# A change to a kernel

A Trainium2 kernel in raw Bass. Each change is traced through the code before it is run; then its result is given, and at the end why.

## The inputs

From the reference program:

~~~python
D_MODEL = 1024
BATCH = 1
SEQ = 512
DEPTH = 1
DEC_BATCH = 1
DEC_SEQ = 64
PAST_LEN = 512
CHUNK = 64
WINDOW = 128
WIN_CHUNKS = WINDOW // CHUNK
ATTN_HEADS = 8
ATTN_KV_HEADS = 2
ATTN_GROUP = ATTN_HEADS // ATTN_KV_HEADS
ATTN_HEAD_DIM = 64
RET_HEADS = 4
RET_KEY_DIM = 128
RET_VALUE_DIM = 256
RET_ROPE_BASE = 10000.0
FFN_HIDDEN = ((8 * D_MODEL + 3 * 256 - 1) // (3 * 256)) * 256
PLE_DIM = 256
NORM_EPS = 1e-6
GN_EPS = 1e-5
IN_SIZES = (ATTN_HEADS * ATTN_HEAD_DIM, ATTN_KV_HEADS * ATTN_HEAD_DIM, ATTN_KV_HEADS * ATTN_HEAD_DIM,
            RET_HEADS * RET_KEY_DIM, RET_HEADS * RET_KEY_DIM, RET_HEADS * RET_VALUE_DIM,
            RET_HEADS * RET_VALUE_DIM, D_MODEL, D_MODEL)
D_IN = sum(IN_SIZES)
kernel_name = 'swa_sink_retention_hybrid_stream_step'
_drawn_inputs = setup_inputs
def setup_inputs(seed: int = 0) -> dict:
    key = jax.random.key(seed)
    ks = jax.random.split(key, 24)
    f32 = jnp.float32
    n_win = min(WINDOW, PAST_LEN)
    def nrm(k, shape, scale):
        return jax.random.normal(k, shape, f32) * scale
    def gain(k):
        return 1.0 + nrm(k, (DEPTH, D_MODEL), 0.01)
    return {
        'x_prompt': nrm(ks[0], (BATCH, SEQ, D_MODEL), 1.0),
        'x_sample': nrm(ks[1], (DEC_BATCH, DEC_SEQ, D_MODEL), 1.0),
        'p_prompt': nrm(ks[2], (DEPTH, BATCH, SEQ, PLE_DIM), 1.0),
        'p_sample': nrm(ks[3], (DEPTH, DEC_BATCH, DEC_SEQ, PLE_DIM), 1.0),
        'cache_attn_k': nrm(ks[4], (DEPTH, DEC_BATCH, n_win, ATTN_KV_HEADS, ATTN_HEAD_DIM), 1.0),
        'cache_attn_v': nrm(ks[5], (DEPTH, DEC_BATCH, n_win, ATTN_KV_HEADS, ATTN_HEAD_DIM), 1.0),
        'state_ret': nrm(ks[6], (DEPTH, DEC_BATCH, RET_HEADS, RET_KEY_DIM, RET_VALUE_DIM), 0.5),
        'g_mix_pre': gain(ks[7]),
        'w_in': nrm(ks[8], (DEPTH, D_MODEL, D_IN), D_MODEL ** -0.5),
        'attn_sinks': nrm(ks[9], (DEPTH, ATTN_HEADS), 1.0),
        'w_branch_attn': nrm(ks[10], (DEPTH, ATTN_HEADS * ATTN_HEAD_DIM, D_MODEL), (ATTN_HEADS * ATTN_HEAD_DIM) ** -0.5),
        'w_branch_ret': nrm(ks[11], (DEPTH, RET_HEADS * RET_VALUE_DIM, D_MODEL), (RET_HEADS * RET_VALUE_DIM) ** -0.5),
        'w_out': nrm(ks[12], (DEPTH, D_MODEL, D_MODEL), D_MODEL ** -0.5),
        'g_mix_post': gain(ks[13]),
        'g_ffn_pre': gain(ks[14]),
        'w_ffn_gate': nrm(ks[15], (DEPTH, D_MODEL, FFN_HIDDEN), D_MODEL ** -0.5),
        'w_ffn_up': nrm(ks[16], (DEPTH, D_MODEL, FFN_HIDDEN), D_MODEL ** -0.5),
        'w_ffn_down': nrm(ks[17], (DEPTH, FFN_HIDDEN, D_MODEL), FFN_HIDDEN ** -0.5),
        'g_ffn_post': gain(ks[18]),
        'w_ple_proj': nrm(ks[19], (DEPTH, PLE_DIM, D_MODEL), PLE_DIM ** -0.5),
        'w_ple_gate': nrm(ks[20], (DEPTH, D_MODEL, D_MODEL), D_MODEL ** -0.5),
    }
def setup_inputs(seed=0):
    import zlib
    import numpy as np
    out = dict(_drawn_inputs(seed))
    spreads = {}
    factors = {'g_mix_pre': 3.462,
     'attn_sinks': 8.0,
     'g_mix_post': 6.909,
     'g_ffn_pre': 7.156,
     'g_ffn_post': 8.0}
    for name, (base, spread) in spreads.items():
        noise = np.random.default_rng([zlib.crc32(name.encode()), seed]).standard_normal(out[name].shape)
        drawn = base * np.exp(spread * noise) if base else spread * noise
        out[name] = __import__('jax').numpy.asarray(drawn.astype(out[name].dtype))
    for name, factor in factors.items():
        out[name] = (out[name] * factor).astype(out[name].dtype)
    return out
~~~

## The kernel

This version passes the check below. Parts that the changes do not touch are left out, as marked.

~~~python
from contextlib import ExitStack
import numpy as np
import concourse.bass as bass
from concourse import mybir
F32 = mybir.dt.float32
F32R = mybir.dt.float32r
ALU = mybir.AluOpType
ACT = mybir.ActivationFunctionType
P = 128
D = 1024
SEQ, DEC = 512, 64
ROWS = SEQ + DEC
HALF = ROWS // 2
PADROWS = ROWS + 64
RT = PADROWS // P
KD = D // P
HEADS, KV, HD = 8, 2, 64
GROUP = HEADS // KV
KW = 2 * P
RH, RK, RV = 4, 128, 256
EV = RV // P
FFN = 2816
FT = FFN // P
# ... lines 24 to 41 left out
U_MRG, J_MRG = U_GATE + 8, J_GATE + 8
# ... lines 43 to 71 left out
    late = np.arange(P)[:, None] >= 64
# ... lines 73 to 83 left out
def unit(base, step=0, i=0):
# ... lines 85 to 87 left out
def wait(eng, sem, value):
    if not (isinstance(value, int) and value <= 0):
        eng.wait_ge(sem, value)
# ... lines 91 to 107 left out
def block_size(b):
    if b == 0:
        return P, P, KW, {1: P}
# ... lines 111 to 117 stand in the diff
PRODUCTS = 7
PLE_FIRST = 6
# ... lines 120 to 132 stand in the diff
    def both(kind, cs):
        return [(kind, c, h) for c in cs for h in range(2)]
    def split(kind, cs):
        return [(kind, c, h) for h in range(2) for c in cs]
    order = both("out", range(4)) + split("out", range(4, KD)) + both("ple", range(PLE_FIRST))
# ... lines 138 to 153 stand in the diff
def last_event(u):
    return EVENT[u] if u[0] == "prod" else EVENT[u + (1,)]
# ... lines 156 to 162 stand in the diff
def weight_places():
    quarter, made, freed = {}, {}, {}
    reader = [0] * 8
    q = 0
    for n, u in enumerate(use_order()):
# ... lines 168 to 174 stand in the diff
        q += q % size
        quarter[u] = q % 8
# ... lines 177 to 181 left out
QUARTER, MADE, FREED = weight_places()
def raw_places():
    place, count, freed, added = {}, {}, {}, {}
    before = [None] * 4
# ... lines 186 to 188 left out
    for u in use_order():
        if u[0] == "prod" and u[2] > 1 or u[0] == "gate" and u[1] >= 4:
            continue
        s = r % 4
        loads[s] += 1
# ... lines 194 to 200 stand in the diff
RAW, LOADS, RAW_FREED, RAW_ADDED = raw_places()
def bank_turns():
    bank, turn = {}, {}
    used = [0] * 6
# ... lines 205 to 214 stand in the diff
                b = FFN_BANK[e[1:]]
            elif e[0] == "ple" and e[1] >= PLE_FIRST:
                b = 4 + e[2]
        bank[e], turn[e] = b, used[b]
        used[b] += 1
# ... lines 220 to 226 stand in the diff
LAST = 2 * KD - 1
LAST_PARTS = ((0, 2), (2, 3))
Y_BEFORE = [sum(Y_DMA[n % 4:n:4]) for n in range(2 * KD)]
Y_SENT = [sum(Y_DMA[q::4]) for q in range(4)]
S_STEP = {PS1: 0, PS2: 1, PS3: 2, PS4: 3}
def encoder_layer(nc, x_p, x_s, p_p, p_s, cache_k, cache_v, state_in, g_mix_pre, w_in, sinks_in,
                  w_ba, w_br, w_out, g_mix_post, g_ffn_pre, w_fg, w_fu, w_fd, g_ffn_post, w_pp, w_pg,
                  table_in, scratch, y_p, y_s, k_p, v_p, r_p, k_s, v_s, r_s):
    with ExitStack() as ctx:
        base = (nc.sbuf_base + 63) // 64 * 64
        cursor = [base]
        def place(name, shape, dt=F32, at=None):
            size = int(np.prod(shape[1:])) * 4
            if at is None:
                at = cursor[0]
                cursor[0] += (size + 31) // 32 * 32
            assert at + size <= nc.sbuf_usable_end, (name, at + size, nc.sbuf_usable_end)
            return nc.alloc_sbuf_tensor_at(name, shape, dt, offset=at)
        def sem(name):
            return ctx.enter_context(nc.semaphore(name))
# ... lines 247 to 260 left out
        ta = place("ta", [P, ROWS])
        tb = place("tb", [P, ROWS])
# ... lines 263 to 272 left out
        a_at, b_at, c_at, d_at = (cursor[0] + n * slab for n in range(4))
# ... lines 274 to 326 left out
        yh = place("yh", [P, KD, ROWS], F32R, at=c_at)
        ml = place("ml", [P, KD, ROWS], F32R, at=e_at)
        yl = place("yl", [P, KD, ROWS], F32R, at=d_at)
# ... lines 330 to 336 stand in the diff
        fl = place("fl", [P, f_tiles, ROWS], F32R, at=fl_at)
        t_low_part = place("t_low_part", [P, 2, KD // 2, HALF], at=fh_at + PLAIN * ROWS * 4)
        t_high_part = place("t_high_part", [P, 2, KD // 2, HALF], at=fl_at + PLAIN * ROWS * 4)
# ... lines 340 to 354 left out
        wd = place("wd", [P, KD, ROWS], at=b_at)
# ... lines 356 to 362 left out
        s_sum = place("s_sum", [P, 4, QUART], at=ph_at)
        cursor[0] = base + P * 4
        sqacc = place("sqacc", [P, ROWS])
        sq_out = place("sq_out", [P, 2, HALF])
# ... lines 367 to 374 stand in the diff
        small = ctx.enter_context(nc.psum_tensor("small", [P, 2048], F32))
# ... lines 376 to 385 left out
        hi_ready, lo_ready, unit_done = sem("hi_ready"), sem("lo_ready"), sem("unit_done")
        neg_ready = sem("neg_ready")
        low_in = {t: sem(f"low_in{t}") for t in BY_DMA}
# ... lines 389 to 392 left out
        pe_done = sem("pe_done")
        bank_read = [sem(f"bank_read{b}") for b in range(6)]
# ... lines 395 to 424 left out
        half_bcast = [sem(f"half_bcast{h}") for h in range(2)]
# ... lines 426 to 431 stand in the diff
        y_ready, y_t, y_rows = sem("y_ready"), sem("y_t"), sem("y_rows")
# ... lines 433 to 441 left out
        wfg_v = w_fg[0].rearrange("(k p) n -> p k n", p=P)
        wfu_v = w_fu[0].rearrange("(k p) n -> p k n", p=P)
        wfd_v = w_fd[0].rearrange("(k p) n -> p k n", p=P)
# ... lines 445 to 450 left out
        def bank_of(e):
            return banks[BANK[e]]
        def xt_of(k):
            return small[:, 1024 * (k % 2):1024 * (k % 2) + ROWS]
        def cols(h):
            return slice(h * HALF, (h + 1) * HALF)
        def raw_of(s):
            return raw[:, s, :] if s < 2 else raw2[:, s - 2, :]
        def hi_of(q):
            return (whi if q < 4 else whi2)[:, q // 2 % 2, q % 2 * QUART:]
# ... lines 461 to 470 stand in the diff
            s = QUARTER[("gate", c)] // 2
# ... lines 472 to 481 left out
        def halves(ap):
            return ap.rearrange("p (h n) -> p h n", h=2)
        block = ctx.enter_context(nc.Block())
        @block.sync
        def _(sp):
# ... lines 487 to 492 left out
            def columns(vs, view, col, k0=0, ks=KD):
                first = (ks + 1) // 2
# ... lines 495 to 537 left out
            def load_two(u, view, col, k0=0, ks=KD):
                s = RAW[u]
                if u in (("out", 2), ("out", 3)):
                    sp.wait_ge(unit_done, U_OUT)
                else:
                    sp.wait_ge(lo_ready, RAW_FREED[u])
                for part in RAW_ADDED.get(u, ()):
                    sp.wait_ge(*low_added(part))
                slot = raw_of(s).rearrange("p (k n) -> p k n", n=P)
                first = (ks + 1) // 2
                sp.dma_start(slot[:, 0:first, :], view[:, k0:k0 + first, col:col + P]).then_inc(loaded[s], 16)
                sp.dma_start(slot[:, first:ks, :], view[:, k0 + first:k0 + ks, col:col + P]).then_inc(loaded[s], 16)
# ... lines 550 to 554 left out
            for c in range(4, KD):
                load_two(("out", c), wo_v, P * c)
# ... lines 557 to 568 stand in the diff
                sp.wait_ge(pe_done, FREED[("gate", c)])
                slot = gate_raw(c).rearrange("p (k n) -> p k n", n=P)
                sp.dma_start(slot, wpg_v[:, :, P * c:P * (c + 1)]).then_inc(gate_in[c - 4], 16)
            for n, (_, c, h) in enumerate(Y_ORDER):
                at, q = slice(c * P, (c + 1) * P), n % 4
                sp.wait_ge(y_rows, n + 1)
                if n == LAST:
# ... lines 576 to 578 left out
                    sp.dma_start(y_p[0][2 * HP:HALF, at], y_row[0:HP, q, 2, :]).then_inc(y_out[q], 16)
# ... lines 580 to 591 left out
        def _(pe):
# ... lines 593 to 922 left out
            several("ffn", [(n, 0) for n in range(4)], yh, yl, ready=lambda k: pe.wait_ge(y_lo, k + 1),
                    hooks={(KD - 1, 2): lambda: half_sums_of(1, (sqr_added, 14))})
            ple_units(range(PLE_FIRST, KD))
            several("ffn", ((0, 1), (1, 1)), yh, yl, ready=lambda k: pe.wait_ge(y_lo, KD + k + 1))
            several("ffn", ((2, 1), (3, 1)), yh, yl)
            for n in (4, 5):
                for h in range(2):
                    half_unit("ffn", n, h, yh, yl)
            lower, upper = slice(0, KD // 2), slice(KD // 2, KD)
            r0, r1 = cols(0), cols(1)
# ... lines 933 to 962 stand in the diff
                half_unit("down", c, 0, fh, fl, ks)
            half_unit("down", c0 + 4, 1, fh, fl, ks)
# ... lines 965 to 968 left out
            def y_transposes(n):
                pe.wait_ge(y_ready, n + 1)
                wait(pe, y_rows, n - 1)
# ... lines 972 to 995 left out
        def _(act):
# ... lines 997 to 1178 left out
            def hi(u):
                if u in (("out", 0), ("out", 1)):
                    act.wait_ge(unit_done, U_OUT - 1 + u[1])
                elif u in (("out", 2), ("out", 3)):
                    act.wait_ge(unit_done, U_OUT)
                elif FREED[u] > 0:
                    act.wait_ge(pe_done, FREED[u])
                q = QUARTER[u]
                dst = hi_of(q)
                if u[0] != "prod":
                    n = (down_tiles(u[1]) if u[0] == "down" else KD) * P
                    act.wait_ge(loaded[RAW[u]], LOADS[u])
                    nc.scalar.activation(dst[:, 0:n], raw_of(RAW[u])[:, 0:n], ACT.Copy).then_inc(hi_ready, 1)
# ... lines 1192 to 1202 stand in the diff
            hi(("out", 2))
            hi(("out", 3))
            def out_tile(c, h):
                e = ("out", c, h)
                act.wait_ge(pe_done, EVENT[e])
# ... lines 1208 to 1210 left out
                else:
                    n = SQUARES.index((c, h))
                    wait(act, sq_added, n - 1)
                    dst = sq_out[:, n % 2, :]
                nc.scalar.activation(dst, bank_of(e), ACT.Square).then_inc(bank_read[BANK[e]], 1)
# ... lines 1216 to 1309 left out
            def copy_out(e, dst):
                act.wait_ge(pe_done, EVENT[e])
                nc.scalar.activation(dst, bank_of(e), ACT.Copy).then_inc(bank_read[BANK[e]], 1)
            def f_high(i):
# ... lines 1314 to 1357 stand in the diff
                else:
                    n = SQUARES.index((c, h))
                    act.wait_ge(sq_added, len(SQUARES) + max(n - 1, 0))
                    dst = sq_out[:, n % 2, :]
                nc.scalar.activation(dst, wd[:, c, cols(h)], ACT.Square).then_inc(sq_ready, 1)
# ... lines 1363 to 1369 stand in the diff
                down_square(c, 0)
# ... lines 1371 to 1430 left out
        def _(dve):
# ... lines 1432 to 1676 left out
            def merge_first(c):
                for n in range(4):
                    if n < 3:
                        split_lo(unit(U_MRG + n + 2, 4, c), n=(GROUP if n == 2 else KD) * P)
                    if n < 2:
                        gated(U_MRG, J_MRG, 4, c, n, c, c)
                        if n == 1:
                            w1, a1 = unit(J_MRG + 1, 4, c)
# ... lines 1685 to 1696 left out
            def merge_second(c, last):
# ... lines 1698 to 1701 left out
                w1, a1 = unit(J_MRG2 + 1, 2, c)
# ... lines 1703 to 1707 left out
            def gate_operand(c):
                dve.wait_ge(hi_ready, MADE[("gate", c)])
                nc.vector.tensor_tensor(gate_low(c), gate_raw(c), gate_high(c).bitcast(F32), ALU.subtract).then_inc(lo_ready, 1)
            def lo(u):
                dve.wait_ge(hi_ready, MADE[u])
                q = QUARTER[u]
                dst, high = lo_of(q), hi_of(q).bitcast(F32)
                if u[0] != "prod":
# ... lines 1716 to 1723 stand in the diff
            def add_square(c, h):
                e = ("out", c, h)
                n = SQUARES.index((c, h))
                dve.wait_ge(bank_read[BANK[e]], TURN[e] + 1)
                wait(dve, sq_added, n)
                nc.vector.tensor_tensor(sqacc[:, cols(h)], sqacc[:, cols(h)], sq_out[:, n % 2, :], ALU.add).then_inc(sq_added, 1)
# ... lines 1730 to 1745 left out
            def scale(k, h, src, n):
# ... lines 1747 to 1821 left out
            def t_sum(t):
# ... lines 1823 to 1827 left out
                else:
                    first, second = ((0, 0), (1, 1))[t // 2], (0, 1)
# ... lines 1830 to 1857 left out
            def sum_of(i, t):
# ... lines 1859 to 1871 stand in the diff
                elif t == PS1:
                    sum_of(i, PS2)
                elif t == PS2:
# ... lines 1875 to 1881 stand in the diff
                    product_operand(i, t)
            first_products(PLAIN, 0)
# ... lines 1884 to 1887 left out
            first_products(PLAIN, 2)
            t_low(3)
# ... lines 1890 to 1897 stand in the diff
                dve.wait_ge(pe_done, EVENT[e])
                nc.vector.tensor_tensor(dst, bank_of(e), kept[:, n, :], ALU.add).then_inc(bank_read[BANK[e]], 1)
            def f_out(i):
                p4, p7 = ("prod", i, PB1), ("prod", i, PS3)
# ... lines 1902 to 1952 stand in the diff
            def add_down_square(c, h):
                n = SQUARES.index((c, h))
                dve.wait_ge(sq_ready, DOWN_SQUARE[(c, h)])
                dve.wait_ge(sq_added, len(SQUARES) + n)
                nc.vector.tensor_tensor(sqacc[:, cols(h)], sqacc[:, cols(h)], sq_out[:, n % 2, :], ALU.add).then_inc(sq_added, 1)
            for c in range(4):
                for h in range(2):
# ... lines 1960 to 1966 stand in the diff
                down_out(c, 0)
# ... lines 1968 to 2022 left out
        def _(pool):
# ... lines 2024 to 2135 left out
            for c in range(KD):
                for h in range(2):
                    e = ("ple", c, h)
                    pool.wait_ge(bank_read[BANK[e]], TURN[e] + 1)
                pool.dma_start(scratch[:, (KD + c) * ROWS:(KD + c + 1) * ROWS], proj[:, c, :]).then_inc(proj_parked, 16)
            pool.wait_ge(sqr_added, 2 * (KD - 1))
            pool.wait_ge(yn_ready, 2 * KD)
            for n in range(2):
# ... lines 2144 to 2157 stand in the diff
            for k in range(KD):
                pool.dma_start(res2[:, k, :], scratch[:, k * ROWS:(k + 1) * ROWS]).then_inc(back_in, 16)
# ... lines 2160 to 2186 left out
~~~

## The check

Each version is built for the chip and then run in the instruction-level simulator with its race detector on. The run must end, and the outputs must be finite and agree with the reference within bounds. A version can fail by a data race, a semaphore race, a deadlock, NaN or inf, wrong values, a read of memory that it has not written, or a refusal by the build. The simulator fills memory that was never written with NaN and refuses most reads of bytes that still belong to an earlier tile.

## Change 1, to the kernel above

~~~diff
--- before.py
+++ after.py
@@ -111,7 +111,13 @@
     if b == RH:
         return DEC, 0, P + DEC, {0: P, 1: DEC}
     return P, 0, KW, {0: P, 1: P}
-GROUPS = (range(0, 8), range(8, 15), range(15, 22))
+GROUPS = (range(0, 4), range(4, 10), range(10, 16), range(16, 22))
+SUMMED = (1, 2)
+F_TILES = 8
+SIX = 6
+DL = KD * (len(GROUPS) - 1)
+COLUMNS = 100
+LOWER = SIX // 2
 PLAIN = 3
 QUART = KD // 2 * P
 HT, HP = 3, HALF // 3
@@ -120,13 +126,25 @@
 FFN_BANK = {(0, 0): 0, (1, 0): 1, (2, 0): 2, (3, 0): 3, (0, 1): 0, (1, 1): 4, (2, 1): 5, (3, 1): 2,
             (4, 0): 3, (4, 1): 1, (5, 0): 4, (5, 1): 5}
 PA0, PS1, PS2, PA1, PS3, PS4, PB1 = range(PRODUCTS)
-OPERANDS_AT = ([[t] for t in range(PRODUCTS)],
-               [[], [], [PA0], [PS1], [PS2], [PA1, PS3], [PS4, PB1]])
 PAIR_BANK = {PA0: 0, PS2: 0, PS3: 0, PB1: 0, PA1: 1, PS1: 2, PS4: 2}
 ADDED = (PS2, PS3, PB1, PS4)
 BY_DMA = (PA0, PA1, PB1)
 def group_of(i):
     return next(g for g, tiles in enumerate(GROUPS) if i in tiles)
+def pairs_of(g):
+    tiles = [i for i in GROUPS[g] if i >= PLAIN]
+    return tiles + ([COLUMNS + 10 * g + m for m in range(KD // 2)] if g in SUMMED else [])
+PAIRS = [i for g in range(len(GROUPS)) for i in pairs_of(g)]
+ORD = {i: n for n, i in enumerate(PAIRS)}
+def is_columns(i):
+    return i >= COLUMNS
+def column_of(i):
+    return (i - COLUMNS) // 10, 2 * (i % 10)
+def depth(i):
+    return SIX // 2 if is_columns(i) else KD // 2
+def by_dma(i, t):
+    return t in BY_DMA and (i, t) != (PLAIN, PA0)
+DMAS = [(i, t) for i in PAIRS for t in BY_DMA if by_dma(i, t)]
 def down_tiles(n):
     return len(GROUPS[n // KD])
 def event_order():
@@ -138,16 +156,19 @@
     order += [("ffn", n, 0) for n in range(4)] + both("ple", range(PLE_FIRST, KD))
     order += [("ffn", n, 1) for n in range(4)] + both("ffn", range(4, 2 * PLAIN))
     for g, tiles in enumerate(GROUPS):
-        order += [("prod", i, t) for i in tiles if i >= PLAIN for t in range(PRODUCTS)]
+        order += [("prod", i, t) for i in pairs_of(g) for t in range(PRODUCTS)]
         c0 = KD * g
-        order += both("down", range(c0, c0 + KD)) if g < 2 else \
-            both("down", range(c0, c0 + 4)) + split("down", range(c0 + 4, c0 + KD))
+        if g == 0:
+            order += both("down", range(c0, c0 + KD))
+        elif c0 == DL:
+            order += both("down", range(c0, c0 + 4)) + split("down", range(c0 + 4, c0 + KD))
     return order + split("gate", range(4)) + both("gate", range(4, KD - 1)) + [("gate", KD - 1, 1), ("gate", KD - 1, 0)]
 def use_order():
     order = [("out", c) for c in range(KD)] + [("ffn", n) for n in range(2 * PLAIN)]
     for g, tiles in enumerate(GROUPS):
-        order += [("prod", i, t) for i in tiles if i >= PLAIN for t in range(PRODUCTS)]
-        order += [("down", KD * g + c) for c in range(KD)]
+        order += [("prod", i, t) for i in pairs_of(g) for t in range(PRODUCTS)]
+        if g not in SUMMED:
+            order += [("down", KD * g + c) for c in range(KD)]
     return order + [("gate", c) for c in range(KD)]
 EVENTS = event_order()
 EVENT = {e: n + 1 for n, e in enumerate(EVENTS)}
@@ -156,7 +177,7 @@
 def low_counts():
     low, n = {}, U_OUT
     for u in use_order():
-        n += 0 if u[0] == "prod" and u[2] in BY_DMA else 1
+        n += 0 if u[0] == "prod" and by_dma(*u[1:]) else 1
         low[u] = n
     return low
 LOW = low_counts()
@@ -168,7 +189,7 @@
         made[u] = U_OUT + n + 1
         if u[0] == "gate":
             if u[1] >= 4:
-                before = ("down", 2 * KD + u[1])
+                before = ("down", DL + u[1])
                 quarter[u], freed[u] = quarter[before], last_event(before)
             continue
         size = 1 if u[0] == "prod" else 2
@@ -194,7 +215,8 @@
         place[u], count[u], freed[u] = s, 32 * loads[s], used[s]
         used[s] = LOW[("prod", u[1], PRODUCTS - 1)] if u[0] == "prod" else LOW[u]
         if before[s] is not None and before[s][0] == "prod":
-            added[u] = [("prod", before[s][1], t) for t in ((PA0, PA1), (PB1,))[before[s][2]]]
+            added[u] = [("prod", before[s][1], t) for t in ((PA0, PA1), (PB1,))[before[s][2]]
+                        if by_dma(before[s][1], t)]
         before[s] = u
         r += 1
     return place, count, freed, added
@@ -205,10 +227,10 @@
     n = 0
     for e in EVENTS:
         if e[0] == "prod":
-            b = PAIR_BANK[e[2]] + 3 * ((e[1] + PLAIN) % 2)
+            b = PAIR_BANK[e[2]] + 3 * (ORD[e[1]] % 2)
         else:
-            if e in (("down", 0, 0), ("down", KD, 0), ("down", 2 * KD, 0)):
-                n = 3 * ((GROUPS[e[1] // KD][-1] + PLAIN + 1) % 2)
+            if e in (("down", 0, 0), ("down", DL, 0)):
+                n = 3 * ((ORD[GROUPS[e[1] // KD][-1]] + 1) % 2)
             b = n % 6
             n += 1
             if e[0] == "ffn":
@@ -220,7 +242,7 @@
     return bank, turn
 BANK, TURN = bank_turns()
 SQUARES = [e[1:] for e in EVENTS if e[0] == "out" and e[1] > 0]
-DOWN_EVENTS = [(c - 2 * KD, h) for kind, c, h in EVENTS if kind == "down" and c >= 2 * KD]
+DOWN_EVENTS = [(c - DL, h) for kind, c, h in EVENTS if kind == "down" and c >= DL]
 DOWN_SQUARE = {e: n + 1 for n, e in enumerate(DOWN_EVENTS)}
 Y_ORDER = [e for e in EVENTS if e[0] == "gate"]
 Y_DMA = [16 if e[2] == 0 else 48 for e in Y_ORDER[:-1]] + [32]
@@ -330,7 +352,7 @@
         wide = place("wide", [P, KD, ROWS], at=a_at)
         res = place("res", [P, KD, ROWS], at=b_at)
         proj = place("proj", [P, KD, ROWS], at=e_at)
-        f_tiles = len(GROUPS[0])
+        f_tiles = F_TILES
         fh_at = e_at + slab
         fl_at = fh_at + f_tiles * ROWS * 4
         fh = place("fh", [P, f_tiles, ROWS], F32R, at=fh_at)
@@ -367,8 +389,22 @@
         sq_at = cursor[0]
         sq_res = place("sq_res", [P, 3, HALF])
         assert cursor[0] <= base + (T_COLS + 2 * ROWS) * 4
+        chunk = LOWER * HALF * 4
+        chunks = [fh_at + n * chunk for n in range(10)]
+        low0_h = place("low0_h", [P, LOWER, HALF], F32R, at=chunks[0])
+        low0_l = place("low0_l", [P, LOWER, HALF], F32R, at=chunks[1])
+        upp_h = place("upp_h", [P, 2, LOWER, HALF], F32R, at=chunks[2])
+        upp_l = place("upp_l", [P, 2, LOWER, HALF], F32R, at=chunks[4])
+        f01_h = place("f01_h", [P, 2, LOWER, HALF], F32R, at=chunks[6])
+        f01_l = place("f01_l", [P, 2, LOWER, HALF], F32R, at=chunks[8])
+        f01 = place("f01", [P, 2, LOWER, HALF], at=chunks[8])
+        y_full = place("y_full", [P, KD, ROWS], at=d_at)
+        f2_h, f2_l, f2 = (y[:, 0:LOWER, HALF:ROWS] for y in (yh, yl, y_full))
+        f3_h = place("f3_h", [P, LOWER, HALF], F32R, at=base + P * 4)
+        f3_l = place("f3_l", [P, LOWER, HALF], F32R, at=base + P * 4 + chunk)
+        f3 = place("f3", [P, LOWER, HALF], at=base + P * 4 + chunk)
         kept = place("kept", [P, 4, HALF], at=kept_at)
-        up = place("up", [P, ROWS], at=sq_at)
+        up = kept[:, 3, :]
         mb = place("mb", [P, ROWS], at=e_at + slab)
         assert e_at + slab + ROWS * 4 <= split_at
         acc = ctx.enter_context(nc.psum_tensor("acc", [P, 2, 2, 512], F32))
@@ -426,6 +462,7 @@
         ph_ready, pl_ready = sem("ph_ready"), sem("pl_ready")
         scaled, res_ready, yn_ready, y_hi, y_lo = sem("scaled"), sem("res_ready"), sem("yn_ready"), sem("y_hi"), sem("y_lo")
         t_ready, t_hi, t_lo, s_ready = sem("t_ready"), sem("t_hi"), sem("t_lo"), sem("s_ready")
+        tf_sum, tf_hi, tf_lo, wd_added = sem("tf_sum"), sem("tf_hi"), sem("tf_lo"), sem("wd_added")
         gate_ready, u3_ready, f_ready, f_hi, f_lo = (
             sem("gate_ready"), sem("u3_ready"), sem("f_ready"), sem("f_hi"), sem("f_lo"))
         res_parked, proj_parked, back_in, res_done = sem("res_parked"), sem("proj_parked"), sem("back_in"), sem("res_done")
@@ -461,10 +498,11 @@
         def lo_of(q):
             return (wlo if q < 4 else wlo2)[:, q // 2 % 2, q % 2 * QUART:]
         def low_added(e):
-            return low_in[e[2]], 16 * (e[1] - PLAIN + 1)
+            return low_in[e[2]], 16 * (sum(t == e[2] for _, t in DMAS[0:DMAS.index(e[1:])]) + 1)
         def quarter_of(i, t):
-            at = QUART if t in (PA1, PB1) else 0
-            return raw_of(RAW[("prod", i, 1 if t == PB1 else 0)])[:, at:at + QUART]
+            n = depth(i) * P
+            at = n if t in (PA1, PB1) else 0
+            return raw_of(RAW[("prod", i, 1 if t == PB1 else 0)])[:, at:at + n]
         def gate_raw(c):
             if c < 4:
                 return raw_of(RAW[("gate", c)])
@@ -557,12 +595,15 @@
             for n in range(2 * PLAIN):
                 load_two(("ffn", n), (wfg_v, wfu_v)[n % 2], P * (n // 2))
             for g, tiles in enumerate(GROUPS):
-                for i in tiles:
-                    if i >= PLAIN:
-                        load_two(("prod", i, 0), wfg_v, P * i)
-                        load_two(("prod", i, 1), wfu_v, P * i)
-                for c in range(KD):
-                    load_two(("down", KD * g + c), wfd_v, P * c, k0=tiles[0], ks=len(tiles))
+                for i in pairs_of(g):
+                    for n in range(2):
+                        if is_columns(i):
+                            load_two(("prod", i, n), wfd_v, P * (column_of(i)[1] + n), k0=tiles[0], ks=SIX)
+                        else:
+                            load_two(("prod", i, n), (wfg_v, wfu_v)[n], P * i)
+                if g not in SUMMED:
+                    for c in range(KD):
+                        load_two(("down", KD * g + c), wfd_v, P * c, k0=tiles[0], ks=len(tiles))
             for c in range(4):
                 load_two(("gate", c), wpg_v, P * c)
             for c in range(4, KD):
@@ -933,30 +974,44 @@
             factors = {PA0: (yh[:, lower, r0], yl[:, lower, r0]), PA1: (yh[:, upper, r0], yl[:, upper, r0]),
                        PS4: (yh[:, upper, r1], yl[:, upper, r1]), PS1: (th[:, 0], tl[:, 0]),
                        PS2: (th[:, 1], tl[:, 1]), PS3: (th[:, 2], tl[:, 2]), PB1: (th[:, 3], tl[:, 3])}
+            sums = {PA0: (low0_h, low0_l), PA1: (upp_h[:, 0], upp_l[:, 0]), PS4: (upp_h[:, 1], upp_l[:, 1]),
+                    PS1: (f01_h[:, 0], f01_l[:, 0]), PS2: (f01_h[:, 1], f01_l[:, 1]), PS3: (f2_h, f2_l),
+                    PB1: (f3_h, f3_l)}
+            def sums_wait(i, t):
+                g = column_of(i)[0]
+                if t == PA0:
+                    pe.wait_ge(f_lo, PLAIN + GROUPS[g][LOWER - 1] + 1)
+                elif t in (PA1, PS4):
+                    pe.wait_ge(f_lo, PLAIN + GROUPS[g][-1] + 1)
+                else:
+                    pe.wait_ge(tf_lo, 3 * LOWER * SUMMED.index(g) + 3 * (LOWER - 1) + {PS1: 1, PS2: 1, PS3: 2, PB1: 3}[t])
             def product(i, t):
                 e = ("prod", i, t)
-                if t in BY_DMA:
+                if by_dma(i, t):
                     pe.wait_ge(*low_added(e))
                 else:
                     pe.wait_ge(lo_ready, LOW[e])
                 if i == PLAIN and t in (PS1, PS2, PS3, PB1):
                     pe.wait_ge(t_lo, (PS1, PS2, PS3, PB1).index(t) + 1)
                 open_bank(e)
-                x_h, x_l = factors[t]
-                for k in range(KD // 2):
+                if is_columns(i):
+                    sums_wait(i, t)
+                x_h, x_l = (sums if is_columns(i) else factors)[t]
+                for k in range(depth(i)):
                     ins = triple(e, weight(e, k), x_h[:, k, :], x_l[:, k, :], k == 0 and t not in ADDED,
-                                 k == KD // 2 - 1, t in ADDED)
+                                 k == depth(i) - 1, t in ADDED)
                 done(ins, e)
             def f_wait(i):
                 pe.wait_ge(f_lo, (3, 4, 6)[i] if i < PLAIN else PLAIN + i + 1)
             for g, tiles in enumerate(GROUPS):
-                for i in tiles:
-                    if i >= PLAIN:
-                        for t in range(PRODUCTS):
-                            product(i, t)
+                for i in pairs_of(g):
+                    for t in range(PRODUCTS):
+                        product(i, t)
+                if g in SUMMED:
+                    continue
                 c0, ks = KD * g, len(tiles)
                 several("down", ((c0, 0), (c0, 1)), fh, fl, ks, ready=lambda k: f_wait(tiles[k]))
-                for c in range(c0 + 1, c0 + (KD if g < 2 else 4)):
+                for c in range(c0 + 1, c0 + (KD if c0 < DL else 4)):
                     for h in range(2):
                         half_unit("down", c, h, fh, fl, ks)
             for c in range(c0 + 4, c0 + KD):
@@ -1192,11 +1247,14 @@
                 elif u[2] in (PA0, PA1, PB1):
                     part = ("prod", u[1], 1 if u[2] == PB1 else 0)
                     act.wait_ge(loaded[RAW[part]], LOADS[part])
-                    nc.scalar.activation(dst[:, 0:QUART], quarter_of(*u[1:]), ACT.Copy).then_inc(hi_ready, 1)
-                    nc.scalar.activation(lo_of(q)[:, 0:QUART], quarter_of(*u[1:]), ACT.Copy, scale=-1.0).then_inc(neg_ready, 1)
+                    n = depth(u[1]) * P
+                    nc.scalar.activation(dst[:, 0:n], quarter_of(*u[1:]), ACT.Copy).then_inc(hi_ready, 1)
+                    if by_dma(*u[1:]):
+                        nc.scalar.activation(lo_of(q)[:, 0:n], quarter_of(*u[1:]), ACT.Copy, scale=-1.0).then_inc(neg_ready, 1)
                 else:
-                    act.wait_ge(s_ready, 4 * (u[1] - PLAIN) + S_STEP[u[2]] + 1)
-                    nc.scalar.activation(dst[:, 0:QUART], s_sum[:, S_STEP[u[2]], :], ACT.Copy).then_inc(hi_ready, 1)
+                    n = depth(u[1]) * P
+                    act.wait_ge(s_ready, 4 * ORD[u[1]] + S_STEP[u[2]] + 1)
+                    nc.scalar.activation(dst[:, 0:n], s_sum[:, S_STEP[u[2]], 0:n], ACT.Copy).then_inc(hi_ready, 1)
             hi(("out", 0))
             hi(("out", 1))
             merged(7)
@@ -1314,44 +1372,81 @@
                 act.wait_ge(f_ready, i - PLAIN + 1)
                 p4 = ("prod", i, PB1)
                 act.wait_ge(bank_read[BANK[p4]], TURN[p4] + 1)
-                nc.scalar.activation(fh[:, i - GROUPS[group_of(i)][0], :], ta[:, :], ACT.Copy).then_inc(f_hi, 1)
-            def product_out(i, t, first, last):
+                g = group_of(i)
+                n = i - GROUPS[g][0]
+                if g not in SUMMED:
+                    nc.scalar.activation(fh[:, n, :], ta[:, :], ACT.Copy).then_inc(f_hi, 1)
+                elif n < LOWER:
+                    nc.scalar.activation(low0_h[:, n, :], ta[:, cols(0)], ACT.Copy)
+                    nc.scalar.activation(f2[:, n, :], ta[:, cols(1)], ACT.Copy).then_inc(f_hi, 1)
+                else:
+                    nc.scalar.activation(upp_h[:, :, n - LOWER, :], halves(ta[:, :]), ACT.Copy).then_inc(f_hi, 1)
+            def f_sums_high(i, parts):
+                g = group_of(i)
+                n = i - GROUPS[g][0] - LOWER
+                if g not in SUMMED or n < 0:
+                    return
+                made = 4 * LOWER * SUMMED.index(g) + LOWER + 3 * n
+                for m in parts:
+                    act.wait_ge(tf_sum, made + m + 1)
+                    dst, src = ((f01_h[:, :, n, :], f01[:, :, n, :]), (f2_h[:, n, :], f2[:, n, :]),
+                                (f3_h[:, n, :], f3[:, n, :]))[m]
+                    nc.scalar.activation(dst, src, ACT.Copy).then_inc(tf_hi, 1)
+            def product_out(i, t, before, after):
                 e = ("prod", i, t)
-                if t in (PA0, PS1, PS2):
+                g = column_of(i)[0] if is_columns(i) else group_of(i)
+                if is_columns(i):
+                    if t in (PA0, PS2, PS3):
+                        n = (PA0, PS2, PS3).index(t)
+                        earlier = sum(is_columns(j) for j in PAIRS[0:ORD[i]])
+                        if earlier > 0:
+                            act.wait_ge(wd_added, 3 * (earlier - 1) + n + 1)
+                        copy_out(e, kept[:, n, :])
+                elif t in (PA0, PS1, PS2):
+                    if before is not None and is_columns(before):
+                        earlier = sum(is_columns(j) for j in PAIRS[0:ORD[i]])
+                        act.wait_ge(wd_added, 3 * earlier)
                     copy_out(e, kept[:, (PA0, PS1, PS2).index(t), :])
-                if t == PA0 and not first:
-                    f_high(i - 1)
-                if not last:
-                    for n in OPERANDS_AT[i == PLAIN][t]:
-                        hi(("prod", i + 1, n))
+                if t == PA0 and before is not None and not is_columns(before):
+                    if g in SUMMED:
+                        f_sums_high(before, (1, 2))
+                    else:
+                        f_high(before)
+                if after is not None:
+                    hi(("prod", after, t))
                 elif t in (1, 3, 5, 6):
-                    hi(("down", KD * group_of(i) + (1, 3, 5, 6).index(t)))
-                if t == PS4:
+                    hi(("down", KD * g + (1, 3, 5, 6).index(t)))
+                if t == PS4 and not is_columns(i):
                     for p in (PA1, PS4):
                         gate = ("prod", i, p)
                         act.wait_ge(bank_read[BANK[gate]], TURN[gate] + 1)
                     nc.scalar.activation(tb[:, :], zt[:, 1, :], ACT.Silu).then_inc(gate_ready, 1)
+                if t == PB1 and g in SUMMED and not is_columns(i):
+                    f_sums_high(i, (0,))
+                    f_high(i)
+            def following(g, i):
+                n = ORD[i] + 1
+                return PAIRS[n] if n < len(PAIRS) and (g in SUMMED or i != pairs_of(g)[-1]) else None
+            def preceding(g, i):
+                return PAIRS[ORD[i] - 1] if i != pairs_of(g)[0] or g - 1 in SUMMED else None
             for g, tiles in enumerate(GROUPS):
-                pairs = [i for i in tiles if i >= PLAIN]
-                for i in pairs:
+                for i in pairs_of(g):
                     for t in range(PRODUCTS):
-                        product_out(i, t, i == pairs[0], i == pairs[-1])
-                f_high(pairs[-1])
+                        product_out(i, t, preceding(g, i), following(g, i))
                 c0 = KD * g
+                if g not in SUMMED:
+                    f_high(pairs_of(g)[-1])
                 if g == 0:
                     act.wait_ge(res_parked, 32)
-                if g < 2:
                     for c in range(KD):
                         for h in range(2):
-                            e = ("down", c0 + c, h)
-                            if g == 0:
-                                copy_out(e, wd[:, c, cols(h)])
+                            copy_out(("down", c0 + c, h), wd[:, c, cols(h)])
                         if c < 4:
                             hi(("down", c0 + c + 4))
                         else:
                             first_products(tiles[-1] + 1, c - 4)
             def down_square(c, h):
-                e = ("down", 2 * KD + c, h)
+                e = ("down", DL + c, h)
                 act.wait_ge(bank_read[BANK[e]], TURN[e] + 1)
                 if c == 0:
                     dst = sqacc[:, cols(h)]
@@ -1363,7 +1458,7 @@
             for c in range(4):
                 down_square(c, 0)
                 down_square(c, 1)
-                hi(("down", 2 * KD + c + 4))
+                hi(("down", DL + c + 4))
             gate_operand(0)
             gate_operand(1)
             for c in range(4, KD):
@@ -1716,8 +1811,8 @@
                     n = (down_tiles(u[1]) if u[0] == "down" else KD) * P
                     src = raw_of(RAW[u])
                 else:
-                    n = QUART
-                    src = s_sum[:, S_STEP[u[2]], :]
+                    n = depth(u[1]) * P
+                    src = quarter_of(*u[1:]) if u[2] in BY_DMA else s_sum[:, S_STEP[u[2]], :]
                 nc.vector.tensor_tensor(dst[:, 0:n], src[:, 0:n], high[:, 0:n], ALU.subtract).then_inc(lo_ready, 1)
             for c in range(2, 4):
                 lo(("out", c))
@@ -1859,13 +1954,14 @@
                 a, b = (("prod", i, n) for n in range(2))
                 for part in (a, b):
                     dve.wait_ge(loaded[RAW[part]], LOADS[part])
-                a0, a1 = raw_of(RAW[a])[:, 0:QUART], raw_of(RAW[a])[:, QUART:2 * QUART]
-                b0, b1 = raw_of(RAW[b])[:, 0:QUART], raw_of(RAW[b])[:, QUART:2 * QUART]
-                s1, s2 = s_sum[:, S_STEP[PS1], :], s_sum[:, S_STEP[PS2], :]
+                n = depth(i) * P
+                a0, a1 = raw_of(RAW[a])[:, 0:n], raw_of(RAW[a])[:, n:2 * n]
+                b0, b1 = raw_of(RAW[b])[:, 0:n], raw_of(RAW[b])[:, n:2 * n]
+                s1, s2 = s_sum[:, S_STEP[PS1], 0:n], s_sum[:, S_STEP[PS2], 0:n]
                 first, second = {PS1: (b0, b1), PS2: (s1, a0), PS4: (s2, a1), PS3: (a0, b0)}[t]
                 if t in (PS2, PS4):
-                    dve.wait_ge(s_ready, 4 * (i - PLAIN) + S_STEP[t])
-                nc.vector.tensor_tensor(s_sum[:, S_STEP[t], :], first, second, ALU.add).then_inc(s_ready, 1)
+                    dve.wait_ge(s_ready, 4 * ORD[i] + S_STEP[t])
+                nc.vector.tensor_tensor(s_sum[:, S_STEP[t], 0:n], first, second, ALU.add).then_inc(s_ready, 1)
             def product_operand(i, t):
                 if t == PA0:
                     sum_of(i, PS1)
@@ -1875,7 +1971,7 @@
                     sum_of(i, PS3)
                 elif t == PA1:
                     sum_of(i, PS4)
-                if t not in BY_DMA:
+                if not by_dma(i, t):
                     lo(("prod", i, t))
             def first_products(i, n):
                 for t in ((PA0, PS1), (PS2, PA1), (PS3, PS4), (PB1,))[n]:
@@ -1890,8 +1986,49 @@
             first_products(PLAIN, 3)
             def f_low(i):
                 dve.wait_ge(f_hi, PLAIN + i + 1)
-                n = i - GROUPS[group_of(i)][0]
-                nc.vector.tensor_tensor(fl[:, n, :], ta[:, :], fh[:, n, :].bitcast(F32), ALU.subtract).then_inc(f_lo, 1)
+                g = group_of(i)
+                n = i - GROUPS[g][0]
+                if g not in SUMMED:
+                    nc.vector.tensor_tensor(fl[:, n, :], ta[:, :], fh[:, n, :].bitcast(F32), ALU.subtract).then_inc(f_lo, 1)
+                elif n < LOWER:
+                    nc.vector.tensor_tensor(low0_l[:, n, :], ta[:, cols(0)], low0_h[:, n, :].bitcast(F32),
+                                            ALU.subtract).then_inc(f_lo, 1)
+                else:
+                    nc.vector.tensor_tensor(upp_l[:, :, n - LOWER, :], halves(ta[:, :]),
+                                            upp_h[:, :, n - LOWER, :].bitcast(F32), ALU.subtract).then_inc(f_lo, 1)
+            def f_sums_low(i, m):
+                g = group_of(i)
+                n = i - GROUPS[g][0] - LOWER
+                if g not in SUMMED or n < 0:
+                    return
+                dve.wait_ge(tf_sum, 4 * LOWER * SUMMED.index(g) + LOWER + 3 * n + 3)
+                dve.wait_ge(tf_hi, 3 * LOWER * SUMMED.index(g) + 3 * n + m + 1)
+                dst, src, high = ((f01_l[:, :, n, :], f01[:, :, n, :], f01_h[:, :, n, :]),
+                                  (f2_l[:, n, :], f2[:, n, :], f2_h[:, n, :]),
+                                  (f3_l[:, n, :], f3[:, n, :], f3_h[:, n, :]))[m]
+                nc.vector.tensor_tensor(dst, src, high.bitcast(F32), ALU.subtract).then_inc(tf_lo, 1)
+            def f_sums(i, late):
+                g = group_of(i)
+                n = i - GROUPS[g][0]
+                if g not in SUMMED:
+                    return
+                made = 4 * LOWER * SUMMED.index(g)
+                if n < LOWER:
+                    if late:
+                        nc.vector.tensor_tensor(f01[:, 0, n, :], ta[:, cols(0)], ta[:, cols(1)], ALU.subtract
+                                                ).then_inc(tf_sum, 1)
+                    return
+                n -= LOWER
+                made += LOWER + 3 * n
+                if late:
+                    nc.vector.scalar_tensor_tensor(f3[:, n, :], f01[:, 1, n, :], -1.0, ta[:, cols(0)], ALU.mult,
+                                                   ALU.subtract).then_inc(tf_sum, 1)
+                    return
+                dve.wait_ge(tf_sum, made)
+                nc.vector.scalar_tensor_tensor(f01[:, 1, n, :], f01[:, 0, n, :], -1.0, ta[:, cols(1)], ALU.mult,
+                                               ALU.subtract).then_inc(tf_sum, 1)
+                nc.vector.tensor_tensor(f2[:, n, :], ta[:, cols(1)], f2[:, n, :], ALU.subtract).then_inc(tf_sum, 1)
+                dve.wait_ge(tf_sum, made + 1)
             def add_kept(i, t, dst, n):
                 e, copied = ("prod", i, t), ("prod", i, (PA0, PS1, PS2)[n])
                 dve.wait_ge(bank_read[BANK[copied]], TURN[copied] + 1)
@@ -1902,51 +2039,84 @@
                 dve.wait_ge(gate_ready, i - PLAIN + 1)
                 dve.wait_ge(f_lo, PLAIN + i)
                 dve.wait_ge(bank_read[BANK[p7]], TURN[p7] + 1)
-                nc.vector.scalar_tensor_tensor(ta[:, cols(1)], up[:, cols(1)], -1.0, tb[:, cols(1)], ALU.mult,
+                nc.vector.scalar_tensor_tensor(ta[:, cols(1)], up, -1.0, tb[:, cols(1)], ALU.mult,
                                                ALU.mult).then_inc(f_ready, 1)
+                dve.wait_ge(f_ready, i - PLAIN + 1)
+                f_sums(i, False)
                 dve.wait_ge(pe_done, EVENT[p4])
                 nc.vector.scalar_tensor_tensor(ta[:, cols(0)], bank_of(p4), -1.0, tb[:, cols(0)], ALU.mult,
                                                ALU.mult).then_inc(bank_read[BANK[p4]], 1)
-            def product_out(i, t, first, last):
-                if t == PS3:
-                    add_kept(i, PS3, up[:, cols(1)], 1)
+            def wd_out(i, t):
+                e = ("prod", i, t)
+                g, c = column_of(i)
+                c, h, op = {PA0: (c, 0, ALU.add), PS1: (c + 1, 1, ALU.subtract), PS2: (c, 1, ALU.add), PA1: (c, 0, ALU.add),
+                            PS3: (c + 1, 1, ALU.subtract), PS4: (c, 1, ALU.add), PB1: (c + 1, 0, ALU.subtract)}[t]
+                dst = wd[:, c, cols(h)]
+                earlier = 3 * sum(is_columns(j) for j in PAIRS[0:ORD[i]])
+                if t in (PA0, PS2, PS3):
+                    dve.wait_ge(bank_read[BANK[e]], TURN[e] + 1)
+                    if t == PS3:
+                        p5 = ("prod", i, PS1)
+                        dve.wait_ge(bank_read[BANK[p5]], TURN[p5] + 1)
+                    nc.vector.tensor_tensor(dst, dst, kept[:, (PA0, PS2, PS3).index(t), :], op).then_inc(wd_added, 1)
+                else:
+                    dve.wait_ge(pe_done, EVENT[e])
+                    if t in (PA1, PS4):
+                        dve.wait_ge(wd_added, earlier + (PA1, PS4).index(t) + 1)
+                    nc.vector.tensor_tensor(dst, dst, bank_of(e), op).then_inc(bank_read[BANK[e]], 1)
+            def product_out(i, t, before, after):
+                g = column_of(i)[0] if is_columns(i) else group_of(i)
+                if is_columns(i):
+                    if t != PA0:
+                        wd_out(i, t)
+                elif t == PS3:
+                    add_kept(i, PS3, up, 1)
                 elif t == PS4:
                     add_kept(i, PS4, zt[:, 1, cols(1)], 2)
                 elif t == PB1:
                     f_out(i)
+                    if g in SUMMED:
+                        p4 = ("prod", i, PB1)
+                        dve.wait_ge(bank_read[BANK[p4]], TURN[p4] + 1)
+                        f_sums(i, True)
+                        f_sums_low(i, 0)
+                        f_low(i)
                 if i == PLAIN and t == PS2:
                     f_half_low(2, 0, 4)
                     f_half_low(2, 1, 5)
-                if not last:
-                    for n in OPERANDS_AT[i == PLAIN][t]:
-                        product_operand(i + 1, n)
+                if after is not None:
+                    product_operand(after, t)
                 elif t in (1, 3, 5, 6):
-                    lo(("down", KD * group_of(i) + (1, 3, 5, 6).index(t)))
-                if t == PS3:
+                    lo(("down", KD * g + (1, 3, 5, 6).index(t)))
+                if t == PS3 and not is_columns(i):
                     add_kept(i, PA1, zt[:, 1, cols(0)], 0)
-                if t == PA0 and not first:
-                    f_low(i - 1)
+                if t == PA0 and before is not None and not is_columns(before):
+                    if g in SUMMED:
+                        f_sums_low(before, 1)
+                        f_sums_low(before, 2)
+                    else:
+                        f_low(before)
+                if t == PA0 and is_columns(i):
+                    wd_out(i, t)
+            def following(g, i):
+                n = ORD[i] + 1
+                return PAIRS[n] if n < len(PAIRS) and (g in SUMMED or i != pairs_of(g)[-1]) else None
+            def preceding(g, i):
+                return PAIRS[ORD[i] - 1] if i != pairs_of(g)[0] or g - 1 in SUMMED else None
             for g, tiles in enumerate(GROUPS):
-                pairs = [i for i in tiles if i >= PLAIN]
-                for i in pairs:
+                for i in pairs_of(g):
                     for t in range(PRODUCTS):
-                        product_out(i, t, i == pairs[0], i == pairs[-1])
-                f_low(pairs[-1])
-                c0 = KD * g
-                if g < 2:
+                        product_out(i, t, preceding(g, i), following(g, i))
+                if g not in SUMMED:
+                    f_low(pairs_of(g)[-1])
+                if g == 0:
                     for c in range(KD):
-                        for h in range(2):
-                            e = ("down", c0 + c, h)
-                            if g == 1:
-                                dve.wait_ge(pe_done, EVENT[e])
-                                nc.vector.tensor_tensor(wd[:, c, cols(h)], bank_of(e), wd[:, c, cols(h)], ALU.add
-                                                        ).then_inc(bank_read[BANK[e]], 1)
                         if c < 4:
-                            lo(("down", c0 + c + 4))
+                            lo(("down", c + 4))
                         else:
                             first_products(tiles[-1] + 1, c - 4)
             def down_out(c, h):
-                e = ("down", 2 * KD + c, h)
+                e = ("down", DL + c, h)
                 dve.wait_ge(pe_done, EVENT[e])
                 nc.vector.tensor_tensor(wd[:, c, cols(h)], bank_of(e), wd[:, c, cols(h)], ALU.add
                                         ).then_inc(bank_read[BANK[e]], 1)
@@ -1960,7 +2130,7 @@
                     down_out(c, h)
                     if c > 0:
                         add_down_square(c, h)
-                lo(("down", 2 * KD + c + 4))
+                lo(("down", DL + c + 4))
             gate_operand(0)
             gate_operand(1)
             for c in range(4, KD):
@@ -2144,14 +2314,13 @@
                 half = slice(n * KD // 2, (n + 1) * KD // 2)
                 pool.dma_start(scratch[:, n * KD // 2 * ROWS:(n + 1) * KD // 2 * ROWS].rearrange("p (k n) -> p k n", n=ROWS),
                                res[:, half, :]).then_inc(res_parked, 16)
-            for i in range(PLAIN, FT):
-                for n, t in enumerate(BY_DMA):
-                    e = ("prod", i, t)
-                    pool.wait_ge(neg_ready, len(BY_DMA) * (i - PLAIN) + n + 1)
-                    if i > PLAIN:
-                        pool.wait_ge(low_in[t], 16 * (i - PLAIN))
-                    q = QUARTER[e]
-                    pool.dma_start(lo_of(q)[:, 0:QUART], quarter_of(i, t).bitcast(F32R), accum_op=ALU.add).then_inc(low_in[t], 16)
+            for n, (i, t) in enumerate(DMAS):
+                e = ("prod", i, t)
+                low, count = low_added(e)
+                pool.wait_ge(neg_ready, n + 1)
+                wait(pool, low, count - 16)
+                pool.dma_start(lo_of(QUARTER[e])[:, 0:depth(i) * P], quarter_of(i, t).bitcast(F32R), accum_op=ALU.add
+                               ).then_inc(low, 16)
             pool.wait_ge(res_parked, 32)
             pool.wait_ge(proj_parked, 16 * KD)
             pool.wait_ge(pe_done, EVENT[("prod", FT - 1, PRODUCTS - 1)])
~~~

### Trace

1. Hunks in order.
- `GROUPS` becomes 0-3, 4-9, 10-15, 16-21; `SUMMED=(1,2)`, `DL=24`, `LOWER=3`.
- `pairs_of`, `PAIRS`, `ORD`, `depth`, `by_dma`, `DMAS`: column pairs 110-113 and 120-123; (3,PA0) leaves the DMA list.
- `event_order`, `use_order`, `low_counts`, `weight_places`, `raw_places`, `bank_turns`, `DOWN_EVENTS`: re-indexed by `ORD` and `DL`.
- New SBUF names over `fh_at` (ten chunks), `d_at` (`y_full`), `base+P*4` (`f3*`); `up = kept[:,3,:]`.
- Semaphores `tf_sum`, `tf_hi`, `tf_lo`, `wd_added`; `low_added`, `quarter_of`.
- Sync: column loads from `wfd_v`, `ks=6`.
- PE: `sums`, `sums_wait`, depth 3 products.
- ACT: `hi`, `f_high`, `f_sums_high`, `product_out`, `following`, `preceding`.
- DVE: `lo`, `sum_of`, `f_low`, `f_sums*`, `wd_out`, `product_out`.
- Pool: loop over `DMAS`.

2. Space. A chunk is 3·288·4 = 3456 bytes, ten are 34560; `fh`+`fl` span 2·8·576·4 = 36864. `f3_l` ends at base+512+6912 = base+7424; `sq_res` already ends at base+512+2304+2304+3456 = base+8576. Nothing grows. Where `kept_at` lies is in lines left out.

3. Algebra of a column pair, with x the f halves and n = 384. `f01[:,0]` = L0−L1, `f01[:,1]` = L1−L0−U1, `f2` = U1−L1, `f3` = −f01[1]−U0 = L0−L1+U1−U0 (L lower tiles, U upper, digit the row half). Weights: S1 = b0+b1, S2 = S1+a0, S3 = a0+b0, S4 = S2+a1. Bank 0 accumulates PA0, PS2, PS3, PB1; bank 2 accumulates PS1, PS4.
- (c,0): a0L0 + a1U0, correct.
- (c,1): [a0L0 + S2(L1−L0−U1)] + [S1(L0−L1) + S4U1]; L0 terms a0−S2+S1 = 0, L1 terms S2−S1 = a0, U1 terms S4−S2 = a1.
- (c+1,0): bank after PB1: L0: a0−S2+b1 = −b0; L1: S2−S3−b1 = 0; U1: −S2+S3+b1 = 0; U0: −b1. Subtracted, b0L0+b1U0.
- (c+1,1): −S1(L0−L1) − [−S1L0 + b1L1 − b1U1·(1)]: after PS3 the bank has L0: −S1, L1: S2−S3 = b1, U1: S3−S2 = −b1. The sum is S1L1 − b1L1 + b1U1 = b0L1 + b1U1. The signs in `wd_out` match.

4. `tf_sum` counts, group 1. Tiles 4, 5, 6 give 1, 2, 3 (`late`). Tile 7: `made`=3, wait 3, increments 4 and 5, wait 4, late increment 6. Tile 9 ends at 12 = `4*LOWER`. ACT waits `made+m+1` = 4, 5, 6 for f01, f2, f3; DVE `f_sums_low` waits 6 before overwriting `f01` with `f01_l`. `tf_hi` and `tf_lo` step 3 per upper tile; `sums_wait` asks 7, 8, 9 in group 1 and 16, 17, 18 in group 2, met by tile 9's m=0 and by pair 110's PA0 step. The counts agree.

5. Read of `f2` on DVE at tile 7: ACT writes `f2[:,0,:]` in `f_high(4)` with `f_hi` 8; DVE waited `f_hi` 8 in `f_low(4)`. Ordered. `ta` reuse: `f_out(5)` waits `f_lo` 8; the late `f_sums(4)` read of `ta` precedes `f_low(4)` on the same FIFO queue. The overwrite of `y_full` upper half, lower k: `factors` reads only `yh[:, upper, r1]` and `yl[:, upper, r1]` in that half, so the products do not touch it.

6. `f_high(4)` writes `low0_h` over `fh` tiles 0-1, read by the group-0 down matmuls. It waits `bank_read` of ("prod",4,PB1), a later PE event. `t_low_part` sits at fh_at+6912 = chunk 2 onward; `upp_h` is first written at tile 7, long after `t_low(3)`. Closed by PE order.

7. Does ACT order deadlock at PB1? DVE: `f_out(7)`, `f_sums`, then waits `tf_hi` 1 and `f_hi` 11. ACT at PB1 first runs `hi(("prod",8,PB1))`, which waits on `FREED` (an earlier PE event) and the load, then `f_sums_high`, `f_high`. `product_operand(8,PB1)` emits nothing on DVE. No cycle appears.

8. `kept` under column pairs. ACT writes `kept[0..2]` for pair 110 with no `wd_added` wait (`earlier`=0). Earlier readers: `add_kept(9,PA1)` and `add_kept(9,PS4)`, awaited by ACT before the Silu of tile 9; `add_kept(9,PS3)` reads `kept[1]`, awaited by DVE in `f_out(9)` before `f_ready`, which `f_high(9)` waits on. ACT PS3 writes `kept[2]`, covered by the same wait. Pair 111 waits `wd_added` 1, 2, 3; tile 10 waits 12; pair 120 waits 10-12. `up = kept[3]` is written only by DVE: `add_kept(i+1,PS3)` follows `f_out(i)`, which now waits on its own `f_ready`.

9. `wd` under DVE. `wd_out(110,PA0)` waits `bank_read` of ACT's copy, which follows ACT's group-0 `copy_out` into `wd`, so the seed is in place. Same-engine read-after-write needs a semaphore by the Trainium skill, "VectorE: DVE Perf Modes". (c,0): PA0 then PA1 waits `wd_added` earlier+1. (c,1): PS2 then PS4 waits earlier+2. (c+1,1): PS1 then PS3 waits p5's `bank_read`. Pair 120 rewrites columns 0-1: DVE waits on ACT's copy, but is 110's PB1 write to (1,0) observed? Later DVE waits such as `f_lo` and `f_ready` for tile 10 onward are increments of later DVE instructions, which covers it.

10. `bank_read` turns. Column PS1 is read by DVE, PA0/PS2/PS3 by ACT, PB1/PA1/PS4 by DVE; each event has one increment. Bank 2 turn PS1 then PS4 accumulates after `open_bank` (body left out). `ORD` parity: tile 3→0, 4→1, 9→6, 110→7, 10→11, 16→21, 21→26; consecutive pairs alternate banks. Down 24 starts at n = 3·(27%2) = 3, opposite tile 21's banks 0-2.

11. DMA counts. `low_added(("prod",4,PA0))` = 16, (3,PA1) = 16, (4,PA1) = 32; the pool waits count−16 and `neg_ready` n+1, and ACT increments `neg_ready` in `DMAS` order. `lo(("prod",3,PA0))` on DVE adds one `lo_ready`, counted in `low_counts`; DVE waited the load in `sum_of`. `RAW_FREED` uses `LOW` of PB1, equal to PS4's `lo`. Order of `hi_ready`: tile 3's own steps and the gap between `first_products` calls are in lines left out.

12. Removed `OPERANDS_AT[1]` delayed tile 4's operands during tile 3. Tile 3 is now last in group 0, `following` gives None, so down 0-3 are made instead at t = 1, 3, 5, 6. `hi(("down",0))` comes at PS1 of tile 3; its quarter's `FREED` is an earlier event by `weight_places`. Quarters: tile 3 takes 7 quarters, down 0 then wraps onto ones just read by (3,PA0) or (3,PS1), both done before ACT's PS1 copy. `f_wait(3)` asks `f_lo` 7, given by `f_low(3)`.

13. dtypes. `f01`, `f2`, `f3` are F32 names over F32R bytes; `f_sums_low` reads `f01` and writes `f01_l` in place, element for element, and PE reads only the F32R names. ACT writes fp32 into `f2`, whose bytes PE reads as `yl` F32R only after `f2_l` rewrites them. `f3` overlays `sqacc`/`sq_out`/`sq_res`, of which `down_square` writes `sqacc` and `sq_out` again after PE's down 24 events, which follow every column product. The read of `f2_h` through `yh` follows ACT's write under that name. The raw-base allocations are aliases placed by offset; each new name is written before its read.

14. Weighing. The algebra closes, the semaphore counts agree, and no cycle or unordered access follows from the printed lines. The riskiest new access is ACT's write of `kept[:, n, :]` for the first column pair, closed by `act.wait_ge(f_ready, …)` in `f_high(9)` and the Silu waits. Next is the fp32 write into `y_full` over bytes PE reads as F32R. The forecast is a pass, with a race or a build refusal as the residual risks.

Verdict before the run: it passes the check (chance of passing: 62 in 100).

### Result

The version passed the check. It also gave the right result on a Trainium2 chip.

## Why change 1 passed

A near version failed with a data race:

~~~text
RaceCondition: Single-core race (core 0)
WRITE(f01_l_154) without proper synchronization with prior op READ(f01_155) which is DVE instruction #798, but this WRITE is only synchronized with DVE instructions through #797.
Prior Instruction I-12931 : DVE TensorScalarPtr wait:S[bank_read0]>=22 out=[dt.float32@f3_159_set:[[864, 128], [1, 288]]] in=[dt.float32@f01_155_set+864:[[1728, 128], [1, 288]], -1, dt.float32@ta_59_set:[[576, 128], [1, 288]]] op0=AluOpType.mult reverse0=False op1=AluOpType.subtract reverse1=False apply_transpose=False is_tensor_scalar_addr=False is_scalar_tensor_tensor=True is_tensor_tensor_scan=False negate_second_output=False  update:S[tf_sum]++1
[cut]
~~~

From that version to this one:

~~~diff
--- before.py
+++ after.py
@@ -1387,5 +1387,5 @@
                 if g not in SUMMED or n < 0:
                     return
-                made = 12 // 3 * LOWER * SUMMED.index(g) + LOWER + 3 * n
+                made = 4 * LOWER * SUMMED.index(g) + LOWER + 3 * n
                 for m in parts:
                     act.wait_ge(tf_sum, made + m + 1)
@@ -2002,4 +2002,5 @@
                 if g not in SUMMED or n < 0:
                     return
+                dve.wait_ge(tf_sum, 4 * LOWER * SUMMED.index(g) + LOWER + 3 * n + 3)
                 dve.wait_ge(tf_hi, 3 * LOWER * SUMMED.index(g) + 3 * n + m + 1)
                 dst, src, high = ((f01_l[:, :, n, :], f01[:, :, n, :], f01_h[:, :, n, :]),
@@ -2012,5 +2013,5 @@
                 if g not in SUMMED:
                     return
-                made = 12 // 3 * LOWER * SUMMED.index(g)
+                made = 4 * LOWER * SUMMED.index(g)
                 if n < LOWER:
                     if late:
~~~

The tightest spot is the aliasing of `f01` and `f01_l`, both placed `at=chunks[8]`. In the DVE `product_out` at PB1, `f_sums(i, True)` reads `f01[:, 1, n, :]` to form `f3`, and the next DVE instruction, in `f_sums_low(i, 0)`, writes `f01_l[:, :, n, :]` over those bytes.

The message names this pair. The prior instruction I-12931 writes `f3`, reads `f01` at +864 elements (slot 1, n = 0) and increments `tf_sum`. The `f01_l` write was ordered only through DVE instruction #797, and the read is #798.

The near version waited only on `tf_hi`. For tile 7 that is `tf_hi` 1, which ACT raises after `tf_sum` 4. That count covers the write of `f01[:, 1]`, but the late read raises count 6. The added line `dve.wait_ge(tf_sum, 4 * LOWER * SUMMED.index(g) + LOWER + 3 * n + 3)` asks for 6 at tile 7 and 12 at tile 9, so the write waits for that read.

The rule comes from the message: queue order on DVE did not count as ordering for this write after a read. A wait covering the reader, or an explicit drain, was needed. The Trainium skill, "VectorE: DVE Perf Modes", measures the same-engine hazard for read-after-write only. Whether the near version gives wrong data on a chip is not run.

The trace in hindsight. Step 4 decided it: the `tf_sum` wait of 6 before `f01_l` overwrites `f01`, recounted as 3 + 3·0 + 3. Step 14 ranked the `kept` write as riskiest instead of this alias.

Step 8 holds in "Pair 111 waits `wd_added` 1, 2, 3; tile 10 waits 12; pair 120 waits 10-12": `earlier` is 1, 4 and 4, which gives those values. Step 13 is wrong in one detail: `f3` starts at base+3968, past the end of `sqacc` at base+2816, so it overlays `sq_out` and `sq_res`, and it is `f3_h` that overlays `sqacc`.

Step 5 stands: it closed the `ta` reuse with the wait on `f_lo` 8, which `f_low(4)` raises after the late read, not with queue order alone. Steps 2, 10, 11 and 12 rested on left-out lines; step 12's quarter placement recounts correctly (down 0 lands on quarters 4 and 5, those of (3,PA0) and (3,PS1)) if `q` advances by `size` in those lines. The pass and the chip result settle the space, build and race doubts.

To carry over. When two SBUF names share one offset and the same engine reads one and then overwrites the other, check that an explicit drain stands between them or that the wait before the write reaches the count raised by the last reader or by a later compute instruction of that engine, not merely the count of the last writer relayed through another engine.
